# A change to a kernel

A Trainium2 kernel in raw Bass. Each change is traced through the code before it is run; then its result is given, and at the end why.

## The inputs

From the reference program:

~~~python
D_MODEL = 2048
BATCH = 1
SEQ = 512
DEPTH = 1
D_MIX = D_MODEL
GROUP_W = D_MIX // 4
S5_W = GROUP_W
S5_CH = 16
S5_GROUPS = S5_W // S5_CH
S5_STATE = 64
S5_DT_MIN = 1e-3
S5_DT_MAX = 1e-1
LRU_W = GROUP_W
LRU_HEADS = 8
LRU_HEAD_DIM = LRU_W // LRU_HEADS
LRU_C = 8.0
CONV_K = 4
RW_W = GROUP_W
RW_HEAD_DIM = 64
RW_HEADS = RW_W // RW_HEAD_DIM
RW_DECAY_LORA = 32
RW_AAA_LORA = 32
RW_GATE_LORA = 96
RW_COLS = 3 * RW_W + RW_DECAY_LORA + RW_AAA_LORA + RW_GATE_LORA
RW_LN_EPS = 64e-5
SSD_W = GROUP_W
SSD_HEAD_DIM = 64
SSD_HEADS = SSD_W // SSD_HEAD_DIM
SSD_GROUPS = 2
SSD_STATE = 128
SSD_CHUNK = 128
SSD_XBC = SSD_W + 2 * SSD_GROUPS * SSD_STATE
IN_COLS = S5_W + 2 * LRU_W + RW_COLS + SSD_W + SSD_XBC + SSD_HEADS
MOE_GROUPS = 8
MOE_PER_GROUP = 8
MOE_EXPERTS = MOE_GROUPS * MOE_PER_GROUP
MOE_TOPK = 2
MOE_DFF = 384
MOE_BLOCK = 128
NORM_EPS = 1e-6
kernel_name = 'hybrid_s5_rglru_rwkv7_ssd_hmoe'
~~~

The reference program's inputs, by name, type and shape:

~~~text
x: float32 [1, 512, 2048]
norm_mix: float32 [1, 2048]
w_in: float32 [1, 2048, 4776]
w_out: float32 [1, 2048, 2048]
s5_lambda_re: float32 [1, 32, 64]
s5_lambda_im: float32 [1, 32, 64]
s5_b_re: float32 [1, 32, 64, 16]
s5_b_im: float32 [1, 32, 64, 16]
s5_c_re: float32 [1, 32, 16, 64]
s5_c_im: float32 [1, 32, 16, 64]
s5_d: float32 [1, 512]
s5_log_dt: float32 [1, 32]
s5_w_glu: float32 [1, 512, 512]
s5_b_glu: float32 [1, 512]
s5_gain: float32 [1, 512]
lru_conv_w: float32 [1, 4, 512]
lru_conv_b: float32 [1, 512]
lru_wa: float32 [1, 8, 64, 64]
lru_ba: float32 [1, 512]
lru_wx: float32 [1, 8, 64, 64]
lru_bx: float32 [1, 512]
lru_a_param: float32 [1, 512]
lru_gain: float32 [1, 512]
rw_mu: float32 [1, 1696]
rw_w0: float32 [1, 512]
rw_w2: float32 [1, 32, 512]
rw_a0: float32 [1, 512]
rw_a2: float32 [1, 32, 512]
rw_g2: float32 [1, 96, 512]
rw_k_k: float32 [1, 512]
rw_k_a: float32 [1, 512]
rw_r_k: float32 [1, 8, 64]
rw_ln_w: float32 [1, 512]
rw_ln_b: float32 [1, 512]
ssd_conv_w: float32 [1, 4, 1024]
ssd_conv_b: float32 [1, 1024]
ssd_dt_bias: float32 [1, 8]
ssd_a_log: float32 [1, 8]
ssd_d: float32 [1, 8]
ssd_norm_w: float32 [1, 512]
norm_ffn: float32 [1, 2048]
moe_w_group: float32 [1, 2048, 8]
moe_b_group: float32 [1, 8]
moe_w_expert: float32 [1, 2048, 64]
moe_b_expert: float32 [1, 64]
moe_w1: float32 [1, 64, 2048, 384]
moe_w3: float32 [1, 64, 2048, 384]
moe_w2: float32 [1, 64, 384, 2048]
norm_final: float32 [2048]
~~~

## The kernel

This version passes the check below. Parts that the changes do not touch are left out, as marked.

~~~python
import itertools
from contextlib import ExitStack
import concourse.bass as bass
from concourse import mybir
P = 128
F32 = mybir.dt.float32
I32 = mybir.dt.int32
ALU = mybir.AluOpType
ACT = mybir.ActivationFunctionType
AX = mybir.AxisListType.X
T = 512
D = 2048
NC = D // P
# ... lines 14 to 22 left out
LW, LA, LG = 32, 32, 96
# ... lines 24 to 29 left out
NG, NPG, NE, FF = 8, 8, 64, 384
B = 64
GR = P // B
NJ = NC // GR
# ... lines 34 to 36 left out
NBLK = NE + 2 * T // B
# ... lines 38 to 41 left out
C_XG = C_LORA + LW + LA
# ... lines 43 to 49 left out
        self.last = None
# ... lines 51 to 53 left out
        self.last = (self.sem, self.n)
    def tell(self, ins, sem, value):
        ins.then_inc(sem, 1)
        self.last = (sem, value)
    def settle(self):
        self.eng.wait_ge(*self.last)
def param_rows():
    a, b = {}, {}
    n = 0
    for name, rows in (("s5_d", 4), ("s5_b_glu", 4), ("s5_gain", 4), ("lru_conv_w", 16), ("lru_conv_b", 4),
# ... lines 64 to 66 left out
        a[name] = (n, rows)
        n += rows
    n = 0
    for name, rows in (("ssd_conv_w", 32), ("ssd_conv_b", 8), ("norm_mix", 16), ("norm_ffn", 16)):
        b[name] = (n, rows)
        n += rows
# ... lines 73 to 76 left out
def build(nc, I, out):
    with ExitStack() as ctx:
# ... lines 79 to 82 left out
        big = sb("big", [P, 96, 512])
        hT = big[:, 0:16, :]
        ring = [big[:, 16 + 8 * i:24 + 8 * i, :].rearrange("p a n -> p (a n)").rearrange("p (k n) -> p k n", k=NC)
# ... lines 86 to 89 left out
        LO = proj[:, 24:26, :]
# ... lines 91 to 125 left out
        ps = [ctx.enter_context(nc.psum_tensor(f"ps{i}", [P, 512], F32)) for i in range(8)]
# ... lines 127 to 192 left out
        wr = wide(82)[:, 0:NC * (NG + NE)].rearrange("p (c n) -> p c n", c=NC)
        W13 = [[wide(i, 12).rearrange("p (c f) -> p c f", c=NC) for i in at_] for at_ in ((62, 24), (0, 12))]
# ... lines 195 to 215 left out
        nums, blockn = rt[:, 5840:5840 + NBLK], rt[:, 5920:5920 + NBLK]
# ... lines 217 to 219 left out
        blockt = wide(82)[:, 0:2 * NTT * NBLK].rearrange("p (q b) -> p q b", b=NBLK)
        fastv = big[:, 77, :].rearrange("p (q t) -> p q t", t=B)
        slot1 = rt[:, 4928:4928 + 2 * NTT * B].rearrange("p (q t) -> p q t", t=B)
        block1 = rt[:, 1280:1280 + 2 * NTT * NBLK].rearrange("p (q b) -> p q b", b=NBLK)
        blockv = wide(74)[:, 0:4 * NTT * NBLK].rearrange("p (q v b) -> p q v b", v=2, b=NBLK)
        gate = sb("gate", [P, 2, NTT])
        slots = sb("slots", [P, 3 * NBLK])
        LAST = NBLK - 2
# ... lines 228 to 231 left out
        idxg = sb("idxg", [P, NBLK], I32)
        idxs = sb("idxs", [P, NBLK], I32)
        stacked = sb("stacked", [P, B])
        gffn = sb("gffn", [P, NC])
        rowi = sb("rowi", [1, P + 2], I32)
# ... lines 237 to 319 left out
        ri_ok, re_ok, rowi_ok = (sem(n) for n in ("ri_ok", "re_ok", "rowi_ok"))
# ... lines 321 to 331 left out
        cbc_in, dtv_ok, dte_ok = sem("cbc_in"), sem("dtv_ok"), sem("dte_ok")
        sconv_ok, silu_ok, z_ok = sem("sconv_ok"), sem("silu_ok"), sem("z_ok")
        xe_ok, seg_ok, segx_ok = (sem(n) for n in ("xe_ok", "seg_ok", "segx_ok"))
        ssq2_ok = sem("ssq2_ok")
        atri_ok = sem("atri_ok")
        mask_ok = sem("mask_ok")
        lo_ok, lot_ok, ksq_ok, knr_ok = (sem(n) for n in ("lo_ok", "lot_ok", "ksq_ok", "knr_ok"))
        cum_ok, dec_ok, rk_ok, rw_ok, moved_in = (sem(n) for n in ("cum_ok", "dec_ok", "rk_ok", "rw_ok", "moved_in"))
        of_ok, am_ok, uz_ok = sem("of_ok"), sem("am_ok"), sem("uz_ok")
        t_full, t_free, u_full, u_free = ([sem(f"{n}{k}") for k in range(2)] for n in ("t_full", "t_free", "u_full", "u_free"))
        vmu_ok, bv_ok = sem("vmu_ok"), sem("bv_ok")
        rh_ok, ro_ok, cen_ok = (sem(n) for n in ("rh_ok", "ro_ok", "cen_ok"))
        var_ok, rwy_ok = sem("var_ok"), sem("rwy_ok")
        x_io = [sem(f"x_io{i}") for i in range(NTT)]
        prm_in, prmB_in = sem("prm_in"), sem("prmB_in")
        s5_in = sem("s5_in")
        w_in_slot = [sem("slab0_in"), sem("slab1_in")]
        wdt_in = sem("wdt_in")
        wglu_in, gates_in = sem("wglu_in"), sem("gates_in")
        dve_s, act_s, pool_s = sem("dve_step"), sem("act_step"), sem("pool_step")
        zero_ok = sem("zero_ok")
        ssq_ok = sem("ssq_ok")
        setup_ok, rs_ok = sem("setup_ok"), sem("rs_ok")
        tr_ok, tr_used = sem("tr_ok"), sem("tr_used")
        prm_tr, prm_col = sem("prm_tr"), sem("prm_col")
        gin_zero, gin_ok = sem("gin_zero"), sem("gin_ok")
        g_tr, g_got = sem("g_tr"), sem("g_got")
        ldt_in = sem("ldt_in")
        s5a_ok = sem("s5a_ok")
        tab_ok, tab_used = sem("tab_ok"), sem("tab_used")
        bu_ok, bu_used, st_ok, st_used = sem("bu_ok"), sem("bu_used"), sem("st_ok"), sem("st_used")
        y_used, gelu_ok = sem("y_used"), sem("gelu_ok")
        mm_ok, mm_used = sem("mm_ok"), sem("mm_used")
        sq_ok = sem("sq_ok")
        conv_ok = sem("conv_ok")
        ta_ok, m2_ok, m_ok = sem("ta_ok"), sem("m2_ok"), sem("m_ok")
        mix_ok = sem("mix_ok")
        proj_ok, proj_got = sem("proj_ok"), sem("proj_got")
        SW = 256
        slabs = [(C_S5 + SW * i, SW) for i in range(C_R // SW)] + [(C_Z + SW * i, SW) for i in range((C_DT - C_Z) // SW)] \
            + [(C_LORA, LW + LA + LG)] + [(C_R + SW * i, SW) for i in range(3 * W // SW)]
        tiles = []
        for s, (c0, wd) in enumerate(slabs):
            parts = [(0, P), (P, P)] if wd == SW else [(0, LW + LA), (LW + LA, LG + SH)]
            for j, (c, w) in enumerate(parts):
                dest = c0 // P if c0 < C_LORA else (24 if c0 < C_Z else 26 + (c0 - C_Z) // P)
# ... lines 378 to 383 stand in the diff
                .rearrange("p (g k) -> p g k", g=NPAIR)
        def flat(x):
            return x.rearrange("p h t -> p (h t)")
        xtp_ok = sem("xtp_ok")
        passed = sem("passed")
        rbias = rt[:, 5760:5760 + NG + NE]
        def wait_y_out(eng, r, k):
            if k == 1:
                eng.wait_ge(y_out[1], 16 * (r + 1))
            elif not isinstance(r, int) or r > 0:
                eng.wait_ge(y_out[0], 16 * r)
        def fbuf(i, j):
            return wide(((62, 66), (70, 24), (28, 32), (36, 40))[i][j])
        gfin = wide(44)
        def OC(c, lv):
            return LEV * (c - c % 2) + 2 * lv + c % 2 + 1
        def stretches(c0, lv):
            if lv == 1:
                return [("pre", c0), ("pre", c0 + 1), ("t", c0, 0)]
            if lv:
                return [("t", c0, lv - 1), ("u", c0, lv - 1)]
            return [("t", c0 - 2, LEV - 1), ("u", c0 - 2, LEV - 1)] if c0 else [("prep", k) for k in range(3)]
        def params(eng, tab, dst, done):
            for name, (r, n) in tab.items():
                src = I[name]
                flat = src.rearrange(" ".join("abcd"[:len(src.shape)]) + " -> (" + " ".join("abcd"[:len(src.shape)]) + ")")
                if name == "rw_mu":
                    flat = flat[0:3 * W]
                eng.dma_start(dst[r:r + n, :], flat.rearrange("(r c) -> r c", c=P)).then_inc(done, 16)
        block = ctx.enter_context(nc.Block())
        @block.sync
        def _(sp):
            for i in range(NTT):
                sp.dma_start(xs[:, i, :], I["x"][0, P * i:P * (i + 1), :]).then_inc(x_io[i], 16)
            wv = I["w_in"][0].rearrange("(c p) n -> p c n", p=P)
            for s, (c0, wd) in enumerate(slabs):
                if s == 1:
                    sp.wait_ge(zero_ok, 1)
                    params(sp, PA, prmA, prm_in)
                if s == 5:
                    sp.wait_ge(g_tr, 8)
                    sp.dma_start(wglu, I["s5_w_glu"][0].rearrange("(k p) n -> p k n", p=P)).then_inc(wglu_in, 16)
                if s >= 2:
                    sp.wait_ge(proj_ok, max(n + 1 for n, t in enumerate(tiles) if t[0] == s - 2))
                sp.dma_start(ring[s % 2][:, :, 0:wd], wv[:, :, c0:c0 + wd]).then_inc(w_in_slot[s % 2], 16)
                if wd != SW:
                    sp.dma_start(ring[s % 2][:, :, wd:wd + SH], wv[:, :, C_DT:]).then_inc(wdt_in, 16)
# ... lines 431 to 457 left out
                    sp.dma_start(xpart[m % 4], x_part(m + 4, I["x"][0])).then_inc(x_io[m % 4], 16)
                if m == 12:
                    sp.wait_ge(ro_ok, NRC - 2)
                    sp.dma_start(wo_rw, wov[:, 8:12, :]).then_inc(wo_in[0], 16)
                    for k in range(2):
                        b, i = at[("gram", NRC - 1, k)]
                        sp.wait_ge(full[b], i + 1)
                    for w, o in (("moe_w_group", 0), ("moe_w_expert", NG)):
                        v_ = I[w][0].rearrange("(c p) n -> p c n", p=P)
                        sp.dma_start(wr[:, :, o:o + v_.shape[2]], v_).then_inc(wr_in, 16)
            sp.wait_ge(ro_ok, NRC)
            sp.wait_ge(rh_ok, NRC)
            for j in range(4):
                sp.wait_ge(x_io[j], X_PARTS[j])
            for i in range(2):
                sp.dma_start(x2[i][:, 0:1792], x2d[P * i:P * (i + 1), 0:1792]).then_inc(x2_in, 16)
            b, i = at[("po", 15)]
            sp.wait_ge(full[b], i + 1)
            sp.wait_ge(rwy_ok, WT)
            for i in range(2, NTT):
                sp.dma_start(x2[i][:, 0:1792], x2d[P * i:P * (i + 1), 0:1792]).then_inc(x2b_in, 16)
            sp.dma_start(gffn[:].rearrange("p (g c) -> p g c", g=GR), I["norm_ffn"][0].rearrange("(g p c) -> p g c", g=GR, c=NJ)).then_inc(gain_in, 16)
            def load13(e, k, w):
                sp.dma_start(W13[k][w].rearrange("p (g c) f -> p g c f", g=GR),
                             I[("moe_w1", "moe_w3")[w]][0][e].rearrange("e (g p c) f -> p (e g) c f", g=GR, c=NJ)).then_inc((w1_in, w3_in)[w][k], 16)
            def load3_part(e, h):
                cs = slice(NJ // 2 * h, NJ // 2 * h + NJ // 2)
                sp.dma_start(W13[1][1].rearrange("p (g c) f -> p g c f", g=GR)[:, :, cs],
                             I["moe_w3"][0][e].rearrange("e (g p c) f -> p (e g) c f", g=GR, c=NJ)[:, :, cs]).then_inc((w3_in[1], w3b_in)[h], 16)
            def load2(e, k):
                sp.dma_start(W2[k], I["moe_w2"][0][e].rearrange("e (p c) n -> p (e c) n", c=FC)).then_inc(w2_in[k], 16)
            load13(slice(0, 1), 0, 1)
            sp.wait_ge(padd_ok, 16)
            load13(slice(0, 1), 0, 0)
            b, n = at[("h2", 7)]
            sp.wait_ge(full[b], n + 1)
            sp.wait_ge(ssx_ok, 8)
            sp.wait_ge(spill01, 32)
            load2(slice(0, 1), 0)
            b, n = at[("out", 4 * NTT - 1)]
            sp.wait_ge(free[b], n + 1)
            load13(slice(1, 2), 1, 0)
            b, n = at[("h2", 4 * NTT - 1)]
            sp.wait_ge(full[b], n + 1)
            sp.wait_ge(ssx_ok, 4 * NTT)
            sp.wait_ge(spill, 32)
# ... lines 504 to 512 stand in the diff
                else:
                    of = bass.ds(sp.value_load(rowi[0:1, bass.ds(block, 1)], min_val=0, max_val=NE - 1), 1)
                for w in range(2):
                    sp.wait_ge(up_ok, ups + (2 * k + w))
                    if w and isinstance(block, int) and block == NE - 1:
                        for h in range(2):
                            load3_part(of, h)
                    else:
                        load13(of, k, w)
                sp.wait_ge(down_ok, downs + k)
                load2(of, k)
# ... lines 524 to 529 stand in the diff
                        load(4 * r - 3, 2 * r - 1, k, 2 * r + k + 2)
            for k in range(2):
                load(4 * before_last + 1, 2 * before_last + 1, k, NE - 2 + k)
            sp.wait_ge(up_ok, nlast * 4 + 2)
            sp.sem_inc(passed, 1)
            for k in range(2):
                sp.wait_ge(y_out[k], nlast * 16 + 16)
                sp.sem_inc(passed, 1)
            for i in range(NTT):
                for k in range(2):
                    sp.dma_start(fbuf(i, k), yd[T * k + P * i:T * k + P * i + P, :]).then_inc(x_io[i], 16)
                if i == 2:
                    sp.dma_start(gfin, I["norm_final"].rearrange("(a d) -> a d", a=1).to_broadcast([P, D])).then_inc(gain_in, 16)
            for i in range(NTT):
                for h in range(2):
                    sp.wait_ge(fin_ok, 2 * i + h + 1)
                    sp.dma_start(out[0, P * i:P * i + P, D // 2 * h:D // 2 * h + D // 2], fbuf(i, 1)[:, D // 2 * h:D // 2 * h + D // 2]).then_inc(out_ok, 16)
            sp.wait_ge(out_ok, 32 * NTT)
        @block.gpsimd
        def _(pool):
            g = Steps(pool, pool_s)
            g.do(nc.gpsimd.memset(ident[:], 0.0))
            nc.gpsimd.memset(ones[:], 1.0)
            nc.gpsimd.memset(zero[:], 0.0)
            nc.gpsimd.memset(halfpi[:], 1.5707963267948966)
            nc.gpsimd.memset(misc[:, :], 0.0)
            nc.gpsimd.memset(epsb[:], EPS)
            nc.gpsimd.memset(prmA, 0.0)
            nc.gpsimd.memset(prmB, 0.0).then_inc(zero_ok, 1)
            nc.gpsimd.memset(lruW, 0.0).then_inc(zero_ok, 1)
            nc.gpsimd.memset(eps64[:], 64e-5)
            nc.gpsimd.iota(tk[:, 0:FINE], pattern=[[1, FINE]], base=0, channel_multiplier=0,
                           allow_small_or_imprecise_dtypes=True)
            nc.gpsimd.iota(tk[:, FINE:], pattern=[[FINE, COARSE]], base=0, channel_multiplier=0,
                           allow_small_or_imprecise_dtypes=True)
            nc.gpsimd.memset(s5C, 0.0)
            nc.gpsimd.memset(Gin[0], 0.0)
            nc.gpsimd.memset(Gin[1], 0.0).then_inc(gin_zero, 1)
            pool.wait_ge(gin_zero, 1)
            nc.gpsimd.affine_select(out=ident[:], in_=ident[:], compare_op=ALU.not_equal, fill=1.0, base=0,
                                    pattern=[[-1, P]], channel_multiplier=1).then_inc(mask_ok, 1)
            nc.gpsimd.memset(tri[:], 1.0)
            nc.gpsimd.memset(rmask[0:64], 1.0)
            nc.gpsimd.memset(emask[:], 1.0)
            nc.gpsimd.memset(blk64[:], 0.0)
            g.do(nc.gpsimd.memset(misc[:, :], 0.0))
            g.settle()
# ... lines 577 to 678 left out
            nc.gpsimd.iota(nums, pattern=[[1, NBLK]], base=0, channel_multiplier=0, **fl)
            for e, a, n, base in ((0, 0, B, 1), (1, ROT, B - ROT, 1), (1, 0, ROT, B - ROT + 1)):
                nc.gpsimd.iota(frank[:, e, a:a + n], pattern=[[1, n]], base=base, channel_multiplier=0, **fl)
            for a, n, base in ((0, NE - 2, 0), (NE - 2, NBLK - NE, NE), (LAST, 2, NE - 2)):
# ... lines 683 to 723 left out
            pool.wait_ge(rowi_ok, 1)
# ... lines 725 to 729 left out
            nc.gpsimd.indirect_dma_start(ydg, bass.IndirectOffsetOnAxis(ap=idxs[:, NBLK - 1:NBLK], axis=0), yb[1], None,
                                         bounds_check=2 * T * GR - 1, oob_is_err=False).then_inc(y_out[1], 16)
            nlast = pool.value_load(rowi[0:1, P:P + 1], min_val=NE // 2 - 1, max_val=NBLK // 2 - 1)
            before_last = pool.value_load(rowi[0:1, P + 1:P + 2], min_val=NE // 2 - 2, max_val=NBLK // 2 - 2)
            with pool.Fori(1, NBLK // 2 - 1) as r:
                with pool.If(r < nlast):
                    for k in range(2):
                        gather(r, k, 2 * r + k, r - 1)
                        scatter(r - 1, k, 2 * r + k - 2, 2 * r + k)
            for k in range(2):
                gather(nlast, k, LAST + k, before_last)
                scatter(before_last, k, 2 * before_last + k, LAST + k)
            scatter(nlast, 0, LAST, None)
        @block.scalar
        def _(act):
            a = Steps(act, act_s)
            act.wait_ge(zero_ok, 1)
            params(act, PB, prmB, prmB_in)
            mu = I["rw_mu"]
            act.dma_start(prmB[MU_LORA:MU_LORA + 1, 0:LW + LA], mu[:, 3 * W:3 * W + LW + LA]).then_inc(prmB_in, 16)
            act.dma_start(prmB[MU_LORA + 1:MU_LORA + 2, 0:LG], mu[:, 3 * W + LW + LA:]).then_inc(prmB_in, 16)
            nc.scalar.activation(st[:, 40:41], epsb[:], ACT.Sqrt)
            for i in range(NTT):
                act.wait_ge(x_io[i], 16)
                if i:
                    act.wait_ge(ssq_ok, i)
                nc.scalar.activation(wide(88), xs[:, i, :], ACT.Square, accum_out=st[:, i:i + 1]).then_inc(ssq_ok, 1)
                act.wait_ge(ssq_ok, i + 1)
                nc.scalar.activation(st[:, 4 + i:5 + i], st[:, i:i + 1], ACT.Sqrt, bias=epsb[:], scale=1.0 / D).then_inc(rs_ok, 1)
            act.dma_start(ldt[:], I["s5_log_dt"][0].rearrange("(g u) -> g u", u=2)).then_inc(ldt_in, 16)
            act.dma_start(prmC[16:32, :], I["s5_lambda_re"][0].rearrange("(g u) n -> g (u n)", u=2)).then_inc(s5_in, 16)
            act.dma_start(prmC[32:48, :], I["s5_lambda_im"][0].rearrange("(g u) n -> g (u n)", u=2)).then_inc(s5_in, 16)
            for r, w in enumerate(("s5_b_re", "s5_b_im")):
                act.dma_start(rawB[:, r], I[w][0].rearrange("(g u) n h -> (u n) g h", u=2)).then_inc(s5_in, 16)
            for r, w in enumerate(("s5_c_re", "s5_c_im")):
                for u in range(2):
                    act.dma_start(dupC[:, r, :, u, :], I[w][0].rearrange("(q g) h n -> (g h) q n", q=WT)).then_inc(s5_in, 16)
            for k, w in enumerate(("ssd_dt_bias", "ssd_a_log", "ssd_d")):
                act.dma_start(cbc[:, k, :], I[w].to_broadcast([P, SH])).then_inc(cbc_in, 16)
            act.dma_start(loraW[0:LW, 0, :], I["rw_w2"][0]).then_inc(gates_in, 16)
            act.dma_start(loraW[LW:LW + LA, 0, :], I["rw_a2"][0]).then_inc(gates_in, 16)
            act.dma_start(loraW[0:LG, 1, :], I["rw_g2"][0]).then_inc(gates_in, 16)
            act.wait_ge(zero_ok, 2)
            for r, w in enumerate(("lru_wa", "lru_wx")):
                wv = I[w][0].rearrange("(t u) i j -> u i t j", u=2)
                for u in range(2):
                    act.dma_start(lruW[64 * u:64 * u + 64, r, :, 64 * u:64 * u + 64], wv[u]).then_inc(gates_in, 16)
# ... lines 777 to 782 stand in the diff
            act.wait_ge(setup_ok, LRDT)
            nc.scalar.activation(s5v[:, 2, :], s5v[:, 1, :], ACT.Exp).then_inc(s5a_ok, 1)
            proj_out(0)
            act.wait_ge(setup_ok, PHASE2)
            nc.scalar.activation(sinF, ph(2), ACT.Sin, scale=6.283185)
            nc.scalar.activation(cosF, ph(3), ACT.Sin, scale=6.283185).then_inc(s5a_ok, 1)
            act.wait_ge(setup_ok, SPA)
            nc.scalar.activation(lsp[:, 1, :], lsp[:, 0, :], ACT.Exp, scale=-1.0).then_inc(s5a_ok, 1)
            def s5_setup():
                for n in range(8):
                    act.wait_ge(g_tr, n + 1)
                    nc.scalar.activation(s5G.rearrange("p r g c -> p (r g c)")[:, 512 * n:512 * n + 512], ps[2 + n % 4][:], ACT.Copy).then_inc(g_got, 1)
                for r in range(2):
                    act.wait_ge(g_tr, 9 + r)
                    for u in range(2):
                        src = ps[2 + r][64 * u:64 * u + 64, :].rearrange("p (g u h) -> p g u h", u=2, h=S5_H)[:, :, u, :]
                        last = nc.scalar.activation(s5C[64 * u:64 * u + 64, r, :, 16 * u:16 * u + 16], src, ACT.Copy,
                                                    scale=1.0 - 2.0 * r)
                    last.then_inc(g_got, 1)
            def use(u, out, func, **kw):
                act.wait_ge(mm_ok, u + 1)
                nc.scalar.activation(out, ps[2 + u % 4][:], func, **kw).then_inc(mm_used, 1)
            def s5_gelu():
                act.wait_ge(y_used, WT)
                nc.scalar.activation(U5, U5, ACT.Gelu_apprx_tanh).then_inc(gelu_ok, 1)
            def s5_glu():
                for q in range(WT):
                    use(U_GLU + q, wk2[:, q, :], ACT.Sigmoid, bias=A("s5_b_glu", q))
            def lru_gates():
                for q in range(WT):
                    use(U_LRU + 2 * q, XL[:, q, :], ACT.Sigmoid, bias=A("lru_ba", q))
                    use(U_LRU + 2 * q + 1, wk[:, 4 + q, :], ACT.Sigmoid, bias=A("lru_bx", q))
                act.wait_ge(setup_ok, SP_)
                act.wait_ge(mm_used, U_LRU + 8)
                for q in range(WT):
                    nc.scalar.activation(wk2[:, 4 + q, :], XL[:, q, :], ACT.Tanh, scale=lsp[:, 4, q:q + 1]).then_inc(ta_ok, 1)
                act.wait_ge(ta_ok, 4)
                for q in range(WT):
                    nc.scalar.activation(XL[:, q, :], XL[:, q, :], ACT.Exp, scale=lsp[:, 5, q:q + 1]).then_inc(ta_ok, 1)
                act.wait_ge(m2_ok, 1)
                nc.scalar.activation(wk2[:, 4:8, :], wk2[:, 4:8, :], ACT.Sqrt).then_inc(m_ok, 1)
                nc.scalar.activation(GL, GL, ACT.Gelu_apprx_tanh).then_inc(m_ok, 1)
            def rms(u, scratch):
                use(u, scratch, ACT.Sqrt, bias=epsb[:], scale=1.0 / W)
            def take(name, out, func=ACT.Copy, part=slice(0, P), cols=slice(0, 512), **kw):
                b, i = at[name]
                act.wait_ge(full[b], i + 1)
# ... lines 830 to 853 left out
            for n in range(NT):
# ... lines 855 to 878 left out
                if n == NT - 2:
                    act.wait_ge(lo_ok, 1)
                    nc.scalar.activation(LO[0:LW, 0, :], LO[0:LW, 0, :], ACT.Tanh).then_inc(lot_ok, 1)
                    nc.scalar.activation(LO[0:LG, 1, :], LO[0:LG, 1, :], ACT.Sigmoid).then_inc(lot_ok, 1)
# ... lines 883 to 891 left out
            for q in range(WT):
                last = nc.scalar.activation(vtmp[:, q, :], V_[:, q, :], ACT.Copy, scale=A("rw_mu", 8 + q))
# ... lines 894 to 908 left out
            def rw_pre(c):
# ... lines 910 to 912 left out
                nc.scalar.activation(rb(c, "UV")[64:128], ps[b][0:64, :], ACT.Copy).then_inc(free[b], 1)
            def rw_t(c, lv):
                k = c % 2
                act.wait_ge(t_full[k], LEV * (c // 2) + lv + 1)
                nc.scalar.activation(Tt(c)[0:64], heads64(ps[k][0:64, 0:256]), ACT.Copy)
                nc.scalar.activation(Tt(c)[64:128], heads64(ps[1 - k][64:128, 0:256]), ACT.Copy).then_inc(t_free[k], 1)
            def rw_chain(c, step):
                if step == 0:
                    take(("y", c), RY, cols=slice(0, 256))
                elif step == 1:
                    for o in range(2):
                        b, i = at[("un", c, o)]
                        act.wait_ge(full[b], i + 1)
                        nc.scalar.activation(UV(c)[0:64, :, o, :], heads64(ps[b][half[o], 0:256]), ACT.Copy, scale=-1.0).then_inc(free[b], 1)
                else:
                    b, i = at[("o", c)]
                    act.wait_ge(full[b], i + 1)
                    nc.scalar.activation(Ot[:, :, RC * c:RC * c + RC], heads64(ps[b][:, 0:256]), ACT.Copy).then_inc(free[b], 1)
                    act.wait_ge(free[b], i + 1)
                    nc.scalar.activation(misc[:, 4:5], misc[:, 5:6], ACT.Copy).then_inc(ro_ok, 1)
# ... lines 933 to 965 left out
            def turned(m):
# ... lines 967 to 971 left out
                nc.scalar.activation(h2T[:, m % 4, :], ps[b][:], ACT.Copy).then_inc(free[b], 1)
# ... lines 973 to 993 left out
            act.wait_ge(rowi_ok, 1)
            nlast = act.value_load(rowi[0:1, P:P + 1], min_val=NE // 2 - 1, max_val=NBLK // 2 - 1)
            def block_(r, k):
                act.wait_ge(up_ok, 4 * r + 2 * k + 1)
                act.wait_ge(sc_ok[k], r + 1)
                nc.scalar.activation(uv[k][:, 0, :], ps[2][:, 0:FF], ACT.Copy, scale=scal[k][:, 1:2]).then_inc(u_ok, 1)
                act.wait_ge(xg_in[k], 16 * (r + 1))
                wait_y_out(act, r, k)
                nc.scalar.activation(yb[k], xg[k], ACT.Copy, scale=scal[k][:, 2:3]).then_inc(pre_ok[k], 1)
# ... lines 1003 to 1006 left out
            with act.Fori(1, NBLK // 2 - 1) as r:
                with act.If(r < nlast):
                    block_(r, 0)
                    block_(r, 1)
            block_(nlast, 0)
            block_(nlast, 1)
# ... lines 1013 to 1020 left out
        def _(dve):
# ... lines 1022 to 1032 left out
            for m in range(NTT * 4):
# ... lines 1034 to 1038 left out
                nc.vector.tensor_tensor(
                    hT[:, 4 * c4:4 * c4 + 4, P * i:P * (i + 1)], ps[2 + m % 4][:].rearrange("p (a n) -> p a n", a=4),
# ... lines 1041 to 1055 left out
            def op(out, a, b, o):
                v.do(nc.vector.tensor_tensor(out, a, b, o))
# ... lines 1058 to 1201 left out
            dve.wait_ge(proj_got, proj_at[7])
            def conv(out, src, name, q, rows, at):
                conv_to(conv_ok, out, src, name, q, rows, at)
            def conv_to(done, out, src, name, q, rows, at):
                col = (A if name == "lru" else Bc)
                v.do(nc.vector.tensor_scalar(out, src, col(name + "_conv_w", 3 * rows + q), col(name + "_conv_b", q), MUL, ADD))
                for sh in (1, 2, 3):
                    v.settle()
                    ins = nc.vector.scalar_tensor_tensor(out=out[:, sh:], in0=src[:, 0:T - sh],
                                                         scalar=col(name + "_conv_w", (3 - sh) * rows + q),
# ... lines 1212 to 1224 left out
                dve.wait_ge(mm_used, u + 1)
                v.do(nc.vector.reciprocal(scratch, scratch))
                v.settle()
                for q in range(WT):
                    v.tell(nc.vector.scalar_tensor_tensor(out=x[:, q, :], in0=x[:, q, :], scalar=gain(q), in1=scratch,
                                                          op0=MUL, op1=MUL), mix_ok, WT * k + q + 1)
            dve.wait_ge(mm_used, U_GLU + WT)
            op(U5, U5, wk2[:, 0:4, :], MUL)
            v.settle()
            rms(U5, wk2[:, 4:8, :], wk2[:, 0, :], U_RMS5, 0, lambda q: A("s5_gain", q))
            v.settle()
            dve.wait_ge(mm_used, U_LRU + 8)
            op(wk[:, 0:4, :], wk[:, 0:4, :], wk[:, 4:8, :], MUL)
            v.settle()
            dve.wait_ge(ta_ok, 4)
            sc(wk[:, 4:8, :], wk2[:, 4:8, :], 1.0, None, ADD)
            v.settle()
            v.do(nc.vector.reciprocal(wk[:, 4:8, :], wk[:, 4:8, :]))
            v.settle()
            v.tell(nc.vector.scalar_tensor_tensor(out=wk2[:, 4:8, :], in0=wk2[:, 4:8, :], scalar=2.0, in1=wk[:, 4:8, :],
                                                  op0=MUL, op1=MUL), m2_ok, 1)
            dve.wait_ge(m_ok, 1)
            op(wk[:, 0:4, :], wk[:, 0:4, :], wk2[:, 4:8, :], MUL)
            v.settle()
            dve.wait_ge(ta_ok, 8)
            for q in range(WT):
                v.do(nc.vector.tensor_tensor_scan(wk[:, 4 + q, :], XL[:, q, :], wk[:, q, :], 0.0, MUL, ADD))
            v.settle()
            dve.wait_ge(m_ok, 2)
            op(XL, wk[:, 4:8, :], GL, MUL)
            v.settle()
            rms(XL, wk[:, 0:4, :], wk2[:, 0, :], U_RMSL, 1, lambda q: A("lru_gain", q))
            v.settle()
            def got(name):
                b, i = at[name]
                dve.wait_ge(full[b], i + 1)
                return ps[b], (free[b], i + 1)
            def shift(x, d, mus):
                n = x.shape[1]
                op(d[:, :, 1:], x[:, :, 0:T - 1], x[:, :, 1:], SUB)
                sc(d[:, :, 0:1], x[:, :, 0:1], -1.0)
                v.settle()
                for k in range(n):
                    v.do(nc.vector.scalar_tensor_tensor(out=x[:, k, :], in0=d[:, k, :], scalar=mus(k), in1=x[:, k, :], op0=MUL, op1=ADD))
                v.settle()
            def rw_mix(step):
# ... lines 1271 to 1276 stand in the diff
                    x = (R_, K_)[step - 1]
                    dve.wait_ge(proj_got, proj_at[12 + 4 * step - 1])
                    shift(x, mixd, lambda k: A("rw_mu", 4 * (step - 1) + k))
            for j in range(8):
                dve.wait_ge(proj_got, proj_at[30 + j])
                if j >= 4:
                    dve.wait_ge(silu_ok, j - 3)
                v.settle()
                conv_to(sconv_ok, wk[:, j % 4, :], XBC[:, j, :], "ssd", j, 8, j + 1)
            dve.wait_ge(cbc_in, 48)
            bias4, a4, d4 = (cbc[:, k:k + 1, :].to_broadcast([P, NSC, SH]) for k in (0, 3, 2))
            sd = [sds[:, k, :].rearrange("p (c h) -> p c h", h=SH) for k in range(8)]
            src, done = got("dt")
            v.tell(nc.vector.tensor_tensor(sd[2], src[:, 0:NSC * DTW].rearrange("p (c h) -> p c h", h=DTW)[:, :, LG:], bias4, ADD), *done)
            v.settle()
            sc(sd[3], sd[2], -1.0)
            v.settle()
            v.tell(nc.vector.tensor_tensor(sd[0], sd[2], sd[3], ALU.max), dtv_ok, 1)
            dve.wait_ge(dte_ok, 2)
            log1p(sds[:, 3, :], sds[:, 1, :], sds[:, 4, :], sds[:, 5, :])
            v.do(nc.vector.scalar_tensor_tensor(out=sds[:, 2, :], in0=sds[:, 2, :], scalar=0.0, in1=sds[:, 3, :], op0=ALU.max, op1=ADD))
            v.settle()
            op(sd[3], sd[2], a4, MUL)
            v.settle()
            v.tell(nc.vector.tensor_scalar(sds[:, 3, :], sds[:, 3, :], -1.0, None, MUL), dtv_ok, 2)
            src, done = got("cs")
            v.settle()
            v.do(nc.vector.tensor_copy(sds[:, 7, :], src[:, 0:32]))
            v.do(nc.vector.tensor_copy(sds[:, 6, :], src[:, 32:64]))
            v.tell(nc.vector.tensor_copy(sds[:, 4, :], src[:, 0:32]), *done)
            v.settle()
            v.tell(nc.vector.tensor_tensor(sds[:, 5, :], sds[:, 6, :], sds[:, 7, :], SUB), dtv_ok, 3)
            dve.wait_ge(dte_ok, 3)
            hs = [P, NSC, SH, 64]
            def heads(x):
                return x.rearrange("p c (h d) -> p c h d", h=SH)
            b, i = at[("xt", 3)]
            dve.wait_ge(free[b], i + 1)
            for c in range(NSC):
                op(XD[:, c, :].rearrange("p (h d) -> p h d", h=SH), XT_[:, c, :].rearrange("p (h d) -> p h d", h=SH),
                   sd[2][:, c].unsqueeze(2).to_broadcast([P, SH, 64]), MUL)
            v.settle()
            dve.wait_ge(silu_ok, 8)
            for c in range(NSC):
                v.tell(nc.vector.tensor_tensor(XE[:, c, :].rearrange("p (h d) -> p h d", h=SH), XD[:, c, :].rearrange("p (h d) -> p h d", h=SH),
                                               sd[5][:, c].unsqueeze(2).to_broadcast([P, SH, 64]), MUL), xe_ok, c + 1)
# ... lines 1323 to 1530 left out
            v.tell(nc.vector.tensor_tensor(wr, wr, colB[:, g0:g0 + NC].unsqueeze(2).to_broadcast([P, NC, NG + NE]), MUL), wrg_ok, 1)
# ... lines 1532 to 1691 left out
            op(block1, blockn.unsqueeze(1).to_broadcast([P, 2 * NTT, NBLK]), b8.unsqueeze(2).to_broadcast([P, 2 * NTT, NBLK]), ALU.is_equal)
            v.settle()
            op(slot1, nums[:, 0:B].unsqueeze(1).to_broadcast([P, 2 * NTT, B]), s8.unsqueeze(2).to_broadcast([P, 2 * NTT, B]), ALU.is_equal)
            v.tell(nc.vector.tensor_tensor(blockt, block1, tokv.unsqueeze(2).to_broadcast([P, 2 * NTT, NBLK]), MUL), tabf_ok, 3)
            v.settle()
            op(blockv[:, :, 0, :], block1, gate[:].rearrange("p k i -> p (k i)").unsqueeze(2).to_broadcast([P, 2 * NTT, NBLK]), MUL)
            for k in range(2):
                ins = nc.vector.tensor_tensor(blockv[:, NTT * k:NTT * k + NTT, 1, :], block1[:, NTT * k:NTT * k + NTT, :],
                                              st[:, 24:24 + NTT].unsqueeze(2).to_broadcast([P, NTT, NBLK]), MUL)
# ... lines 1701 to 1718 left out
            tab, none, row, wrap = src[:, 0:NBLK], rt[:, 2560:2560 + NBLK], rt[:, 3200:3200 + NBLK], rt[:, 3360:3360 + NBLK]
            sc(none, tab, 0.0, float(NROW * GR), ALU.is_equal, MUL)
            sc(wrap, tab, T + 0.5, -float(T * GR), ALU.is_gt, MUL)
            sc(slotv[:, 0:NBLK, 2], tab, T + 0.5, None, ALU.is_lt)
# ... lines 1723 to 1727 left out
            v.tell(nc.vector.tensor_scalar(idxg[:, 2:NBLK], wrap[:, 2:NBLK], gcol, None, ADD), idx_ok, 2)
            v.tell(nc.vector.tensor_scalar(idxs[:, 0:NBLK], row, gcol, None, ADD), idx_ok, 3)
            dve.wait_ge(ri_ok, 2)
            sc(picks, ptok, wrap[:, NBLK - 1:NBLK], None, ALU.is_equal)
            v.settle()
            src, done = got("row")
            v.do(nc.vector.tensor_copy(rowi[0:1, 0:P], src[0:1, 0:P]))
# ... lines 1735 to 1740 left out
            v.do(nc.vector.tensor_copy(rowi[0:1, P:P + 1], sm[11][0:1, 1:2]))
            v.tell(nc.vector.tensor_scalar(rowi[0:1, P + 1:P + 2], sm[11][0:1, 1:2], -1.0, None, ADD), rowi_ok, 1)
            src, done = got("slots")
            v.tell(nc.vector.tensor_copy(slotv[:, 0:NBLK, 0:2], src[:, 0:2 * NBLK].rearrange("p (v b) -> p b v", v=2)), idx_ok, 4)
            dve.wait_ge(rowi_ok, 1)
            nlast = dve.value_load(rowi[0:1, P:P + 1], min_val=NE // 2 - 1, max_val=NBLK // 2 - 1)
# ... lines 1747 to 1767 left out
            with dve.Fori(1, NBLK // 2 - 1) as r:
                with dve.If(r < nlast):
                    block_(r, 0, r, 1)
                    block_(r, 1, r + 1, 0)
            block_(nlast, 0, nlast, 1)
            block_(nlast, 1, None, None)
# ... lines 1774 to 1802 left out
        def _(pe):
# ... lines 1804 to 1839 left out
            def s5_in_mm(p):
# ... lines 1841 to 1844 left out
                for r in range(2):
                    for k in (p, p + 1):
                        rows = slice(32 * (k % 4), 32 * (k % 4) + 32)
                        last = nc.tensor.matmul(ps[2 + 2 * (k % 2) + r][:], s5G[rows, r, k, :], U5[rows, k // 4, :], start=True, stop=True)
# ... lines 1849 to 1894 left out
            def ssd_dt():
                pe.wait_ge(proj_got, proj_at[25])
                pe.wait_ge(mm_used, U_RMSL + 1)
                o, done = fill("dt")
                for i in range(NTT):
                    last = nc.tensor.transpose(o[:, DTW * i:DTW * (i + 1)], LO[0:DTW, 1, P * i:P * (i + 1)], ident[0:DTW, 0:DTW])
# ... lines 1901 to 1925 left out
                    nc.tensor.matmul(o[:], ones[:], ATRI[c % 2][:, 4 * k:4 * k + 4, :].rearrange("p h l -> p (h l)"),
                                     start=True, stop=True).then_inc(done, 1)
                o, done = fill(("score", c))
                for g in range(2):
                    last = nc.tensor.matmul(o[:, P * g:P * g + P], XBC[:, 4 + g, cols], XBC[:, 6 + g, cols], start=True, stop=True)
                last.then_inc(done, 1)
                pe.wait_ge(xe_ok, c + 1)
                for i in range(2):
                    b, n = at[("bt", i)]
                    pe.wait_ge(free[b], n + 1)
                o, done = fill(("state", c))
                for g in range(2):
                    last = nc.tensor.matmul(o[:, 256 * g:256 * g + 256], BT[:, c, g, :], XE[:, c, 256 * g:256 * g + 256], start=True, stop=True)
                last.then_inc(done, 1)
                if c:
                    b, n = at[("state", c - 1)]
                    pe.wait_ge(free[b], n + 1)
                    o, done = fill(("off", c))
                    for g in range(2):
                        last = nc.tensor.matmul(o[:, 256 * g:256 * g + 256], XBC[:, 6 + g, cols], SH_[:, (c - 1) % 2, 256 * g:256 * g + 256],
                                                start=True, stop=True)
                    last.then_inc(done, 1)
            def ssd_diag(c):
                b, n = at[("score", c)]
                pe.wait_ge(free[b], n + 1)
                o, done = fill(("diag", c))
                for h in range(SH):
                    last = nc.tensor.matmul(o[:, 64 * h:64 * h + 64], DM[:, c % 2, h, :], XD[:, c, 64 * h:64 * h + 64], start=True, stop=True)
                last.then_inc(done, 1)
            def ssd_out():
                b, n = at[("diag", NSC - 1)]
                pe.wait_ge(free[b], n + 1)
                for q in range(WT):
                    o, done = fill(("yt", q))
                    for c in range(NSC):
                        last = nc.tensor.transpose(o[:, P * c:P * c + P], YT[:, c, P * q:P * q + P], ident[:])
                    last.then_inc(done, 1)
            def ssd_rms():
                pe.wait_ge(ssq2_ok, 1)
                o, done = fill("rms_s")
                for q in range(WT):
                    last = nc.tensor.matmul(o[:], ones[:], wk2[:, 4 + q, :], start=(q == 0), stop=(q == WT - 1))
                last.then_inc(done, 1)
            for n, (s, c, wd, d) in enumerate(tiles):
                pe.wait_ge(w_in_slot[s % 2], 16 * (s // 2 + 1))
                if n >= 2:
# ... lines 1972 to 1978 stand in the diff
                                            start=(k == 0), stop=(k == NC - 1))
                    if n == NT - 1 and k == 5:
                        ssd_rms()
                    step, off = divmod(NC * (n - 4) + k - NC // 2, 12)
                    if off == 0:
                        s5_step(step)
                last.then_inc(proj_ok, 1)
                if n == 0:
                    s5_params()
                if n == 3:
                    s5_setup()
                if n == 18:
                    s5_glu()
                if n == 19:
                    rms(U_RMS5, 0, wk2[:, 0, :])
                if n == 20:
                    lru_gates()
                if n == 23:
                    rms(U_RMSL, 1, wk2[:, 0, :])
                if n == 26:
                    ssd_dt()
                if n == 27:
                    ssd_cs()
                    ssd_tokens()
                if n >= 28 and n % 2 == 0 and n < 28 + 2 * NSC:
                    ssd_chunk((n - 28) // 2)
                if n >= 29 and n % 2 and n < 29 + 2 * NSC:
                    ssd_diag((n - 29) // 2)
                if n == 28 + 2 * NSC:
                    ssd_out()
            assert NT > 28 + 2 * NSC
            ready = [U5[:, q, :] for q in range(WT)] + [XL[:, q, :] for q in range(WT)] + [Z_[:, q, :] for q in range(WT)]
            issued = [0]
            def out_part(where):
                for at_ in range(issued[0], issued[0] + SHARE[where]):
                    m, j = divmod(at_, PO)
                    n, h = divmod(m, 2)
                    c, i = divmod(j, 2)
                    b, k = at[("po", m)]
                    if at_ == 0:
                        pe.wait_ge(mix_ok, 12)
                        pe.wait_ge(proj_got, NT)
                    if j == 0:
                        pe.wait_ge(wo_in[n % 2], 32 * (n // 2 + 1))
                        if k:
                            pe.wait_ge(free[b], k)
# ... lines 2025 to 2043 left out
            for q in range(WT):
                for r, (k0, k1, t) in enumerate(((0, LW, 0), (LW, LW + LA, 0), (0, LG, 1))):
                    o, done = fill(("lora", q, r))
                    nc.tensor.matmul(o[:], loraW[k0:k1, t, P * q:P * q + P], LO[k0:k1, t, :], start=True, stop=True).then_inc(done, 1)
# ... lines 2048 to 2193 left out
            def logits(n):
# ... lines 2195 to 2197 left out
                for c in range(4 * ncol, 4 * ncol + 4):
                    last = nc.tensor.matmul(lo_[:, (NG + NE) * i:(NG + NE) * (i + 1)], h2T[:, n % 4, P * (c - 4 * ncol):P * (c - 4 * ncol) + P], wr[:, c, :],
                                            start=(c == 0), stop=(c == NC - 1))
# ... lines 2201 to 2245 left out
            def tables():
                pe.wait_ge(tabf_ok, 3)
                o, done = fill("tab")
                for q in range(2 * NTT):
                    for g in range(GR):
                        last = nc.tensor.matmul(o[B * g:B * g + B, 0:NBLK], slot1[:, q, :], blockt[:, q, :],
# ... lines 2252 to 2255 left out
                for q in range(2 * NTT):
                    for g in range(GR):
                        last = nc.tensor.matmul(o[B * g:B * g + B, 0:2 * NBLK], slot1[:, q, :], blockv[:, q].rearrange("p v b -> p (v b)"),
# ... lines 2259 to 2327 left out
            pe.wait_ge(rowi_ok, 1)
            nlast = pe.value_load(rowi[0:1, P:P + 1], min_val=NE // 2 - 1, max_val=NBLK // 2 - 1)
            with pe.Fori(1, NBLK // 2 - 1) as r:
                with pe.If(r < nlast):
                    pair(r, False)
            pair(nlast, False, False)
# ... lines 2334 to 2341 left out
            for i in range(NTT):
# ... lines 2343 to 2348 left out
                if i == 0:
                    pe.wait_ge(y_ok[1], NQ * nlast + NQ)
# ... lines 2351 to 2367 left out
~~~

## The check

Each version is built for the chip and then run in the instruction-level simulator with its race detector on. The run must end, and the outputs must be finite and agree with the reference within bounds. A version can fail by a data race, a semaphore race, a deadlock, NaN or inf, wrong values, a read of memory that it has not written, or a refusal by the build. The simulator fills memory that was never written with NaN and refuses most reads of bytes that still belong to an earlier tile.

## Change 1, to the kernel above

~~~diff
--- before.py
+++ after.py
@@ -378,6 +378,8 @@
                 tiles.append((s, c, w, dest + j))
         NT = len(tiles)
         proj_at = {d: n + 1 for n, (_, _, _, d) in enumerate(tiles)}
+        LORA_TILE = proj_at[24] - 1
+        lora_high = big[0:LW + LA, 81, :]
         U_GLU, U_RMS5, U_LRU, U_RMSL = 0, 4, 5, 13
         def ph(k):
             return wk[:, 2 * k:2 * k + 2, :].rearrange("p a n -> p (a n)")[:, 0:NPAIR * (FINE + COARSE)]\
@@ -504,9 +506,6 @@
             load13(slice(1, 2), 1, 1)
             sp.wait_ge(xg_in[0], 16)
             load2(slice(1, 2), 1)
-            sp.wait_ge(rowi_ok, 1)
-            nlast = sp.value_load(rowi[0:1, P:P + 1], min_val=NE // 2 - 1, max_val=NBLK // 2 - 1)
-            before_last = sp.value_load(rowi[0:1, P + 1:P + 2], min_val=NE // 2 - 2, max_val=NBLK // 2 - 2)
             def load(ups, downs, k, block):
                 if isinstance(block, int):
                     of = slice(block, block + 1)
@@ -524,6 +523,9 @@
             with sp.Fori(1, NE // 2 - 1) as r:
                 for k in range(2):
                     load(4 * r - 3, 2 * r - 1, k, 2 * r + k)
+            sp.wait_ge(rowi_ok, 1)
+            nlast = sp.value_load(rowi[0:1, P:P + 1], min_val=NE // 2 - 1, max_val=NBLK // 2 - 1)
+            before_last = sp.value_load(rowi[0:1, P + 1:P + 2], min_val=NE // 2 - 2, max_val=NBLK // 2 - 2)
             with sp.Fori(NE // 2 - 1, NBLK // 2 - 1) as r:
                 with sp.If(r < nlast):
                     for k in range(2):
@@ -777,6 +779,8 @@
             def proj_out(n):
                 s, c, wd, d = tiles[n]
                 act.wait_ge(proj_ok, n + 1)
+                if n == LORA_TILE:
+                    nc.scalar.activation(lora_high, ps[n % 2][wd:2 * wd, :], ACT.Copy)
                 nc.scalar.activation(proj[0:wd, d, :], ps[n % 2][0:wd, :], ACT.Copy).then_inc(proj_got, 1)
             act.wait_ge(setup_ok, S5COL)
             nc.scalar.activation(s5v[:, 0, :], colC[:, 0:16], ACT.Exp).then_inc(s5a_ok, 1)
@@ -1271,6 +1275,9 @@
                 if step == 0:
                     for k, rows in enumerate((LW + LA, LG)):
                         dve.wait_ge(proj_got, proj_at[24 + k])
+                        if k == 0:
+                            op(LO[0:rows, 0, :], LO[0:rows, 0, :], lora_high, ADD)
+                            v.settle()
                         shift(LO[0:rows, k:k + 1, :], mixd[0:rows, k:k + 1, :], lambda _: colB[0:rows, MU_LORA + k:MU_LORA + k + 1])
                     v.tell(nc.vector.tensor_copy(misc[:, 6:7], misc[:, 7:8]), lo_ok, 1)
                 else:
@@ -1972,7 +1979,13 @@
                     pe.wait_ge(proj_got, n - 1)
                 if n == 25:
                     pe.wait_ge(wdt_in, 16)
-                for k in range(NC):
+                if n == LORA_TILE:
+                    for k in range(NC // 2):
+                        for g in range(2):
+                            kg = NC // 2 * g + k
+                            last = nc.tensor.matmul(ps[n % 2][wd * g:wd * g + wd, :], ring[s % 2][:, kg, c:c + wd], hT[:, kg, :],
+                                                    start=(k == 0), stop=(k == NC // 2 - 1))
+                for k in range(NC if n != LORA_TILE else 0):
                     if n == 0 and k % 4 == 0:
                         pe.wait_ge(tr_used, NTT * 4 - 3 + k // 4)
                     last = nc.tensor.matmul(ps[n % 2][0:wd, :], ring[s % 2][:, k, c:c + wd], hT[:, k, :],
~~~

### Trace

1. Hunks in order.
 - Setup names `LORA_TILE = proj_at[24] - 1` and `lora_high = big[0:64, 81, :]`.
 - SP: `sp.wait_ge(rowi_ok, 1)` and the loads of `nlast` and `before_last` leave their place ahead of `def load`.
 - SP: the same three lines return after `sp.Fori(1, NE // 2 - 1)`.
 - ACT `proj_out`: for the LoRA tile, an extra copy of `ps[n % 2][64:128]` into `lora_high`.
 - DVE `rw_mix(0)`: adds `lora_high` into `LO[0:64, 0, :]`, then settles.
 - PE: the LoRA tile becomes two 8-step accumulations on two halves of one bank, and the usual k loop runs zero times for it.

2. Tile numbers. Columns before `C_R` are 512 + 1024 = 1536, so six slabs give tiles 0 to 11. From `C_Z` to `C_DT` there are 512 + 1024 columns, so six more slabs give tiles 12 to 23. The LoRA slab is s = 12: tile 24 has `c = 0, wd = 64, d = 24`, and tile 25 has width 104. The existing `if n == 25: pe.wait_ge(wdt_in, 16)` agrees. So `LORA_TILE` is 24, the bank is `ps[0]` and the slot is `ring[0]`.

3. PE matmuls. First trip: k = 0, g = 0, kg = 0 into `ps[0][0:64]` with start, then g = 1, kg = 8 into `ps[0][64:128]` with start. Middle: k = 4 uses kg 4 and 12. Last: k = 7 uses kg 7 and 15 with stop. All sixteen contraction chunks occur once. Does the second start clear the first sum? The Trainium skill's PSUM page confines a start to the bank times the written 32-partition quadrants; quadrants 0-1 and 2-3 are disjoint. Column position 64 with 64 columns is aligned. `last` is the final matmul, and the TensorE page says matmuls complete in program order, so one `proj_ok` increment covers both halves.

4. The skipped loop body. Are `s5_step` calls lost? At n = 24, `divmod(16*20 + k - 8, 12)` gives 312 + k: step 26 at k = 0 and step 27 at k = 12. These are no longer called. Could they hold work? `s5_glu()` is issued at the end of n = 18, whose last index is 16*14 + 15 - 8 = 231, step 19. The GLU takes the gelu of `U5`, and ACT gates that gelu on `y_used` reaching WT, so all S5 outputs must be issued by step 19. The body of `s5_step` is left out, but S5 input and output work cannot remain for step 26. The `n == 0` and `n == NT - 1` branches do not apply to 24.

5. ACT copy. It sits after `act.wait_ge(proj_ok, 25)` and before the copy that increments `proj_got`. Partitions 64..127 to 0..63 is a shift also present in `rb(c, "UV")[64:128]` from `ps[b][0:64, :]`, and source and destination have 64 partitions by 512 elements. PE's next use of `ps[0]`, tile 26, waits `proj_got >= 25`. Is the first copy complete then? ACT is strict FIFO per the skill, and the increment belongs to the later instruction reading the same bank, so that increment follows both copies.

6. DVE add. `proj_got >= proj_at[24]` = 25 precedes it, and `v.settle()` precedes `shift`. Both SBUF inputs start at partition 0, so the quadrants match. The sum of the halves equals the old full sum up to rounding. Does anything else own `big` slot 81 between tile 24 and this read? The `wk`, `wk2` and `mixd` placements are left out; the printed lines show `wr` at 82 upward and `fastv` at 77, neither covering 81. No failure follows from what is printed.

7. The moved SP wait. The removed block carried one wait, `rowi_ok >= 1`. What in the first loop still relies on it? The loop calls `load(4 * r - 3, 2 * r - 1, k, 2 * r + k)`. `r` is the `Fori` register, so `isinstance(block, int)` is false and the other branch runs:
 `of = bass.ds(sp.value_load(rowi[0:1, bass.ds(block, 1)], min_val=0, max_val=NE - 1), 1)`.
 Trip r = 1, k = 0 reads `rowi[0, 2]`; k = 1 reads `rowi[0, 3]`. Trip r = 16 reads 32 and 33. The last trip, r = 30, reads 60 and 61. All are reads of `rowi`, now ahead of the wait.

8. Who writes those entries? DVE's `nc.vector.tensor_copy(rowi[0:1, 0:P], src[0:1, 0:P])`, after `got("row")`. The only printed signal after it is the `rowi_ok` increment on the entry at P + 1. `rowi` is its own `sb` tensor, and no earlier initialisation is printed.

9. Does another wait order SP behind that copy? Inside `load`, `up_ok` and `down_ok` are waited only after the `value_load`, so they cannot cover trip r = 1, k = 0. Before the loop SP waits `ssx_ok`, `spill` and `xg_in[0] >= 16`. The last is the first gather of block 0. Pool reaches `pool.wait_ge(rowi_ok, 1)` ahead of its loop, whose gathers start at r = 1; the block 0 gather itself is in left-out lines. `idxg[:, 2:NBLK]` is produced separately under `idx_ok` 2, so the first two columns are filled by other, earlier work. The DVE `rowi` copy comes after `idx_ok` 3 and after a PE result named "row". A gather of block 0 needs none of that, so `xg_in[0]` is not shown to follow the copy.

10. Later trips are helped if PE's up or down steps happen to follow `rowi_ok`. PE waits `rowi_ok` before its own loop, but the first pair precedes that, and the first SP trip needs no PE count before its register load. SP can therefore read `rowi[0, 2]` while DVE has yet to write it. Depending on timing, the read returns unwritten bytes or meets the write; either way the pair is unordered.

11. The second loop, `nlast` and `before_last` stay behind the moved wait, so they are sound. The wait at its new place cannot cycle either: DVE's `rowi` chain does not use weights of blocks 2 onward.

12. The LoRA split traces as correct. The failure is expected at SP's `value_load` of `rowi` in the first weight loop, which lost its `rowi_ok` wait. The primary forecast is an unordered SBUF access between SP and DVE; the close alternative is that the early read is caught as unwritten memory, with the seen order of the block 0 gather the remaining uncertainty.

Verdict before the run: it fails with a data race (chance of passing: 11 in 100).

### Result

The version read memory that it had not written, or went out of bounds.

~~~text
RuntimeError: Attempt to read data for sbuf tensor rowi (id: 40) accessed memory that's uninitialized
~~~

## Trying a fix

Steps 7 to 10 found this. The message's tensor `rowi` is read by the `value_load` inside `load`, before DVE's copy. SP must wait for `rowi_ok` before the first `Fori`; the `nlast` and `before_last` loads may stay after it. A wait inside `load` would only repeat it.

~~~diff
--- before.py
+++ after.py
@@ -521,8 +521,8 @@
                 sp.wait_ge(down_ok, downs + k)
                 load2(of, k)
+            sp.wait_ge(rowi_ok, 1)
             with sp.Fori(1, NE // 2 - 1) as r:
                 for k in range(2):
                     load(4 * r - 3, 2 * r - 1, k, 2 * r + k)
-            sp.wait_ge(rowi_ok, 1)
             nlast = sp.value_load(rowi[0:1, P:P + 1], min_val=NE // 2 - 1, max_val=NBLK // 2 - 1)
             before_last = sp.value_load(rowi[0:1, P + 1:P + 2], min_val=NE // 2 - 2, max_val=NBLK // 2 - 2)
~~~

The wait now precedes every register load from `rowi`, including both later ones, so each follows DVE's copy. It stands after the same DMAs as in the passing kernel, with only the definition of `load` between, so no new cycle arises. The remaining risk is the LoRA split: left-out lines may place another live buffer on slot 81 of `big`, which would show as wrong values or a race. That risk is moderate to small. Chance of passing: 83 in 100.

The patched version passed the check.

The run confirms that SP's `rowi` reads are valid once the wait precedes the first `Fori`, and that the LoRA split, run with it, agrees with the reference; the patched version was not run on a chip. The patch cures the fault. It gives up the deferral: blocks 2 to 61 again load behind `rowi_ok`, and only the `nlast` and `before_last` loads stay moved.

## Why change 1 failed

The deciding rule is the check's own: a register load of bytes never written is refused. In the kernel before the change, the same wait stood ahead of every `load` call.

A chip could be harmed too: the Trainium skill's architecture page says engines run independently and meet only through semaphores. SP could take a stale index and load another expert's weights (not run).

The trace in hindsight. Step 12 chose the wrong symptom. It forecast "an unordered SBUF access between SP and DVE" and made the unwritten read the alternative, after step 10 had left it at "either way the pair is unordered".

Step 8 already held the deciding facts: `rowi` is its own `sb` tensor, and no earlier initialisation is printed. One detail of step 8 is false: `rowi_ok` is not the only printed signal after the copy, since DVE's later `tensor_copy` into `slotv` raises `idx_ok` to 4; no printed line of SP waits for that count before the loop. Step 9 added that the `value_load` precedes every wait inside `load`, while the copy waits for `got("row")`. An early arrival made the unwritten read the symptom to rank first, and the check refuses that by name.

Step 5 also calls its partition move one that is "also present" in the `rb(c, "UV")` copy; that copy goes the other way, from partitions 0..63 to 64..127. The slip does not bear on the failure. Step 5 rests on the ScalarE queue being strict FIFO. That is an order of the queue, and "that increment follows both copies" is an inference from it. The patched version leaves those lines alone and passed; that settles nothing about a chip.

To carry over. When a semaphore wait moves past a loop, list every read in the loop's callees, including register-indexed ones taken only for non-integer arguments. If the buffer's only writes stand behind that semaphore, nothing initialises it and the reader can arrive first, rank an unwritten read above a race.
